# A change to a kernel

A Trainium2 kernel in Tile. Each change is traced through the code before it is run; then its result is given, and at the end why.

## The inputs

From the reference program:

~~~python
D_MODEL = 1024
BATCH = 1
SEQ = 512
DEPTH = 1
DEC_BATCH = 8
DEC_SEQ = 4
PAST_LEN = 4096
PAGE_SIZE = 128
N_META = 16
N_HEADS = 8
QK_NOPE_DIM = 64
QK_ROPE_DIM = 32
V_HEAD_DIM = 64
Q_RANK = 256
KV_RANK = 256
CONV_CH = 512
CONV_WIDTH = 31
D_FF = 2816
ROPE_THETA = 10000.0
EPS = 1e-6
Q_BLOCK = 128
ATTN_WIDTH = N_HEADS * V_HEAD_DIM
MIX_WIDTH = ATTN_WIDTH + CONV_CH
Q_HEAD_DIM = QK_NOPE_DIM + QK_ROPE_DIM
IN_COLS = Q_RANK + KV_RANK + QK_ROPE_DIM + 2 * CONV_CH
SOFTMAX_SCALE = Q_HEAD_DIM ** -0.5
kernel_name = "hybrid_mla_conformer_conv_step"
_first_inputs = setup_inputs
_narrow_inputs = setup_inputs
~~~

The reference program's inputs, by name, type and shape:

~~~text
x_prompt: float32 [1, 512, 1024]
x_sample: float32 [8, 4, 1024]
cache_kv_latent: float32 [1, 320, 128, 256]
cache_k_rope: float32 [1, 320, 128, 32]
state_conv: float32 [1, 8, 30, 512]
page_table: int32 [8, 32]
meta_tokens: float32 [16, 1024]
ffn1_norm: float32 [1, 1024]
ffn1_w_gate: float32 [1, 1024, 2816]
ffn1_w_up: float32 [1, 1024, 2816]
ffn1_w_down: float32 [1, 2816, 1024]
mix_norm: float32 [1, 1024]
w_in: float32 [1, 1024, 1568]
q_norm: float32 [1, 256]
w_uq: float32 [1, 256, 768]
kv_norm: float32 [1, 256]
w_uk: float32 [1, 256, 8, 64]
w_uv: float32 [1, 256, 8, 64]
conv_w: float32 [1, 31, 512]
conv_b: float32 [1, 512]
conv_ln_g: float32 [1, 512]
conv_ln_b: float32 [1, 512]
attn_grp_norm: float32 [1, 512]
conv_grp_norm: float32 [1, 512]
w_out: float32 [1, 1024, 1024]
ffn2_norm: float32 [1, 1024]
ffn2_w_gate: float32 [1, 1024, 2816]
ffn2_w_up: float32 [1, 1024, 2816]
ffn2_w_down: float32 [1, 2816, 1024]
final_norm: float32 [1024]
~~~

## The kernel

This version passes the check below. Parts that the changes do not touch are left out, as marked.

~~~python
from contextlib import ExitStack
import concourse.bass as bass
import concourse.tile as tile
from concourse import mybir
from concourse._compat import with_exitstack
F32 = mybir.dt.float32
F32R = mybir.dt.float32r
I32 = mybir.dt.int32
AF = mybir.ActivationFunctionType
ALU = mybir.AluOpType
AX = mybir.AxisListType
D = 1024
KD = 8
FF = 2816
NF = 22
GROUPS = (8, 7, 7)
PLAIN1 = 5
PLAIN = 4
NP = 528
NS = 32
T = NP + NS
H2 = T // 2
HP2 = NP // 2
META = 16
NQ = T - META
HQ = NQ // 2
S0 = NQ - NS
H = 8
QT = 128
CW = 31
EPS = 1e-6
SCALE = 96.0 ** -0.5
NPOOL = 320
NEG = -1.0e30
PAD = CW - 1 - META
SEG = PAD + NP
GL = SEG + 8 * (CW - 1 + 4)
NORM0 = 15.5
NORM_LAT = 2.2
RS_LAT = 4.05
LAT_LAT = 1.5
SC_LAT = 4.41
PT_LAT = 0.82
US_LAT = 4.96
UP_LAT = 0.5
CS_LAT = 1.73
CN_LAT = 8.16
AN_LAT = 3.71
TAP_PACE = 1.05
CN_WAIT = 8.0
PAGE_TIME = 6.62
AHEAD = 3
NEW_AT = 12
WORKERS = 2
PAGE_LAT = 2.04
WEIGHT_TIME = 0.0
LAST_W = 30
STEPS = "q0k1plr23ue4567"
PLAN = [c for c in STEPS if c not in "pe"]
QS_LAT = 1.23
QN_LAT = 2.12
QL_LAT = 0.96
QB_LAT = 1.7
QSPLIT = 10
BANKS = dict(mm=4, sa=2, nr=1, cv=1)
BANK_OF = dict(mm="mm", nr="nr", sa="sa", pr="mm", cv="cv")
ENDS = [0, 0, 0, 1, 0, 0, 0, 0, 1, 1, 1, 1, 1, 1, 1, 1]
C_ID = 0
C_MASK = C_ID + 128
C_SMASK = C_MASK + 128
C_END = C_SMASK + 64
P_F1 = 0
P_MIX = 8
P_Q = 16
P_KV = 18
P_AG = 20
P_CG = 24
P_F2 = 28
P_FIN = 36
P_CB = 44
P_LG = 48
P_LB = 52
P_CWT = 56
P_END = P_CWT + 4 * CW
def v2(ap):
    return ap.rearrange("p (a b) -> p a b", a=2)
# ... lines 87 to 116 left out
):
    nc = tc.nc
    PS = bass.MemoryType.PSUM
    const = ctx.enter_context(tc.tile_pool(name="const", bufs=1))
    arena = ctx.enter_context(tc.tile_pool(name="arena", bufs=8))
    tmp = ctx.enter_context(tc.tile_pool(name="tmp", bufs=8))
    wpool = ctx.enter_context(tc.tile_pool(name="wpool", bufs=3))
    small = ctx.enter_context(tc.tile_pool(name="small", bufs=2))
    dram = ctx.enter_context(tc.tile_pool(name="dram", bufs=1, space=bass.MemoryType.DRAM))
    ps_s = ctx.enter_context(tc.tile_pool(name="ps_s", bufs=1, space=PS))
    slots = {"hq": 4, "x": 8, "y": 8, "z": 5, "w": 4, "g": 4}
    def U(tag, shape, dt=F32, name="u"):
        return arena.tile(shape, dt, tag=tag, bufs=slots[tag], name=name)
    def Tm(shape=None, name="t"):
        return tmp.tile(shape or [128, T], F32, tag="t", bufs=10, name=name)
    def MM(name="mm", who="mm"):
        return [SS([128, 512], name, who) for _ in range(2)]
    turn = [t for t in BANKS for _ in range(BANKS[t])]
    def MF():
        out = []
        for _ in range(2):
            turn.append(turn.pop(0))
            out.append(ps_s.tile([128, 512], F32, tag=turn[-1], bufs=BANKS[turn[-1]], name="mm"))
        return out
    def halves(fn, dst, ps, *srcs, r=slice(0, 128), n=HQ):
        for a in range(2):
            c = slice(a * n, a * n + n)
            last = fn(dst[:, c], ps[a][r, 0:n], *(x[:, c] for x in srcs))
        return last.ins
    def SS(shape, name="ss", who="mm"):
        return ps_s.tile(shape, F32, tag=BANK_OF[who], bufs=BANKS[BANK_OF[who]], name=name)
    def v_mul(o, i, x):
        return nc.vector.tensor_tensor(out=o, in0=i, in1=x, op=ALU.mult)
    def s_copy(o, i):
        return nc.scalar.activation(out=o, in_=i, func=AF.Copy)
    def S1(name, n=1, who=""):
        return small.tile([128, n], F32, tag=f"s{n}{who if n == 1 else ''}", bufs={1: {"": 2, "a": 12}.get(who, 8), NS: 2, 256: 4}[n], name=name)
    cst = const.tile([128, C_END], F32, name="cst")
    par = const.tile([128, P_END], F32, name="par")
    ones_c = const.tile([128, 128], F32, name="ones_c")
    unit = const.tile([128, 128], F32R, name="unit")
    lowm = const.tile([128, 1], F32, name="lowm")
    hlb = const.tile([128, 4], F32, name="hlb")
    epsb = const.tile([128, 1], F32, name="epsb")
    pg_sb = const.tile([8, 32], I32, name="pg_sb")
    pr_sb = const.tile([128, 64], I32, name="pr_sb")
    ln_sb = const.tile([128, 1], I32, name="ln_sb")
    ident = cst[:, C_ID:C_ID + 128]
    def col(c):
        return par[:, c:c + 1]
    def behind(ins, *others):
        for o in others:
            if o is not None:
                tc.add_manual_dep(ins.ins, o.ins.name, mybir.DependencyInfo(
                    mybir.DependencyClass.NoSync, mybir.DependencyReason.DATA), reason="the order in which the products need them")
        return ins
    stream = []
    first_new = set()
    prepared = set()
    def add_w(ap, n):
        stream.append((ap, n))
    def add_ffn(gu, dn, apart=0, plain=NF, skip=0):
        f0 = 0
        for nf in GROUPS:
            for f in range(f0, f0 + nf):
                if f == plain:
                    first_new.add(len(stream))
                if skip <= f < plain < NF:
                    prepared.add(len(stream))
                add_w(gu[f], 2048 if f < plain else 0)
            for d in range(KD - (apart if f0 + nf == NF else 0)):
                add_w(dn[d, :, 128 * f0:128 * (f0 + nf)], 128 * nf)
            f0 += nf
# ... lines 190 to 197 left out
    add_w(w_uv_t, 1024)
    for d, e in [(d, 1) for d in range(KD)] + [(d, 0) for d in range(KD)]:
        add_w(w_out_t[d, :, 512 * e:512 * e + 512], 512)
    mixers = range(mixers[0], len(stream))
# ... lines 202 to 214 left out
    def w_dma(upto):
        while st["dma"] < min(upto, len(subs)):
            i, c0, n = subs[st["dma"]]
            if n == 0:
# ... lines 219 to 224 left out
                st["dma"] += 1
                continue
            t = wpool.tile([128, n], F32, tag="wr", bufs=3, name="wr")
            nc.sync.dma_start(out=t, in_=stream[i][0][:, c0:c0 + n])
# ... lines 229 to 231 left out
    def w_split(upto):
        while st["split"] < min(upto, len(subs)):
# ... lines 234 to 236 left out
            if n == 0:
                splits[j] = seven(*subs[j][0:2])
                st["split"] += 1
                w_dma(j + 8)
                continue
            raw = raws.pop(j)
            hi = wpool.tile([128, n], F32R, tag="wh", bufs=3, name="wh")
            lo = wpool.tile([128, n], F32R, tag="wl", bufs=3, name="wl")
            nc.scalar.activation(out=hi, in_=raw, func=AF.Copy)
            eng = nc.vector if subs[j][0] in prepared else nc.gpsimd
            eng.tensor_tensor(out=lo, in0=raw, in1=hi.bitcast(F32), op=ALU.subtract)
            splits[j] = (hi, lo)
            st["split"] += 1
            w_dma(j + (3 if subs[j][0] in mixers else 4))
    def seven(i, m):
# ... lines 252 to 254 left out
        hi = wpool.tile([128, 512], F32R, tag="wh", bufs=3, name="wh")
        lo = wpool.tile([128, 512], F32R, tag="wl", bufs=3, name="wl")
        nc.scalar.activation(out=hi, in_=w, func=AF.Copy)
        ordered = i in first_new or (i - 1 in first_new and m == 0)
        ins = nc.vector.tensor_tensor(out=lo, in0=w, in1=hi.bitcast(F32), op=ALU.subtract)
        if ordered:
            last_sum[0] = behind(ins, last_sum[0])
        if m == 0:
            raws[i, "s"] = U("y" if i in first_new else "x", [128, 512], F32, "ws")
        if m < 4:
            t = raws[i, "s"]
            out, x, y, op = [(t, a21, a22, ALU.add), (t, t, a11, ALU.subtract), (t, a12, t, ALU.subtract),
                             (a11, a11, a21, ALU.subtract)][m]
            ins = nc.vector.tensor_tensor(out=out, in0=x, in1=y, op=op)
            last_sum[0] = behind(ins, last_sum[0]) if ordered else ins
        if m == 3:
            raws.pop((i, "s"))
# ... lines 272 to 275 left out
        def __init__(self):
            self.i = st["use"]
            self.j = first_sub[self.i]
            st["use"] += 1
        def at(self, c, n=128):
            j = self.j + c // 512
            c %= 512
            w_split(j + 1)
            hi, lo = splits[j]
            return hi[:, c:c + n], lo[:, c:c + n]
        def product(self, m):
            w_split(self.j + m + 1)
            return splits[self.j + m]
        def spent(self, m):
            splits.pop(self.j + m)
            w_split(self.j + m + 4)
        def done(self, c):
            j = self.j + c // 512
            splits.pop(j)
            w_split(j + 4)
    def mm3(ps, wh, wl, xh, xl, n, first, last, m=128):
        for o, pairs in ((0, ((wh, xh), (wh, xl))), (1, ((wl, xh),))):
            for j, (w, x) in enumerate(pairs):
                for a in range(2):
                    nc.tensor.matmul(
                        out=ps[a][:m, 0:n],
                        lhsT=w,
                        rhs=x[:, a * n:(a + 1) * n],
                        start=first and o == 0 and j == 0,
                        stop=last and o == 1,
                    )
    class Ev:
        def __init__(self):
            self.at = None
            self.val = None
        def set(self, val=None, after=0.0):
            self.at = clock[0] + after
            self.val = val
        @property
        def ready(self):
            return self.at is not None and self.at <= clock[0]
    class Sleep:
        def __init__(self, us):
            self.us = us
# ... lines 320 to 323 left out
    def spawn(gen, prio):
        serial[0] += 1
        procs.append([prio, serial[0], clock[0], None, gen])
    def run():
        while procs:
            ready = []
            nxt = None
            for p in procs:
                if p[3] is not None:
                    if p[3].at is None:
                        continue
                    t = max(p[3].at, p[2])
                else:
                    t = p[2]
                if t <= clock[0]:
                    ready.append(p)
                elif nxt is None or t < nxt:
                    nxt = t
            if not ready:
                assert nxt is not None, "processes wait for each other"
                clock[0] = nxt
                continue
            p = min(ready, key=lambda q: (q[0], q[1]))
            p[3] = None
            try:
                y = next(p[4])
            except StopIteration:
                procs.remove(p)
                continue
            if isinstance(y, Ev):
                p[3] = y
            elif isinstance(y, Sleep):
                p[2] = clock[0] + y.us
            else:
                clock[0] += y
                p[2] = clock[0]
# ... lines 360 to 362 left out
    def rsqrt(ssums, oi, q, t0=0, site=0, scale=1.0, times=1.0):
        p1 = SS([128, q], "p1", "nr")
        for i, ssum in enumerate(ssums):
            for j in range(4):
                nc.tensor.matmul(
                    out=p1[32 * j:32 * j + 32, :], lhsT=ones_c[:, 0:32], rhs=ssum[:, t0 + q * j:t0 + q * j + q],
                    start=(i == 0), stop=(i == len(ssums) - 1), tile_position=(0, 32 * j),
                )
        scale *= (0.5, 2.0, 1.0)[oi]
        r = tmp.tile([128, 3, q], F32, tag="r", bufs=1, name="r")
        r0, r1, rx = (r[:, i] for i in range(3))
        if times != 1.0:
            newton3(p1, r0, r1, rx, scale, times)
        else:
            newton(p1, r0, r1, scale)
        nc.vector.tensor_copy(out=r1.bitcast(F32R), in_=r0)
        rr = tmp.tile([128, q], F32R, tag="rr", bufs=1, name="rr")
        last_rsqrt[0] = nc.vector.scalar_tensor_tensor(out=rr, in0=r1, scalar=lowm[:, 0:1], in1=r0, op0=ALU.mult, op1=ALU.add)
        return rr
    def newton3(p1, r0, r1, rx, scale=1.0, times=1.0):
        x = rx
        i = r1.bitcast(I32)
        nc.vector.tensor_scalar(out=x, in0=p1, scalar1=scale, scalar2=EPS, op0=ALU.mult, op1=ALU.add)
        nc.vector.tensor_scalar(out=i, in0=x.bitcast(I32), scalar1=1, scalar2=None, op0=ALU.logical_shift_right)
        nc.vector.tensor_scalar(out=r0.bitcast(I32), in0=i, scalar1=-1.0, scalar2=1597463007.0, op0=ALU.mult, op1=ALU.add)
        for n in range(3):
            f = times if n == 2 else 1.0
            nc.vector.tensor_tensor(out=r1, in0=x, in1=r0, op=ALU.mult)
            nc.vector.scalar_tensor_tensor(out=r1, in0=r1, scalar=-0.5 * f, in1=r0, op0=ALU.mult, op1=ALU.mult)
            nc.vector.scalar_tensor_tensor(out=r0, in0=r1, scalar=1.5 * f, in1=r0, op0=ALU.add, op1=ALU.mult)
    def newton(p1, r0, r1, scale=1.0):
        nc.scalar.activation(out=r0, in_=p1, func=AF.Sqrt, scale=scale, bias=epsb[:, 0:1])
        nc.vector.reciprocal(out=r0, in_=r0)
        nc.vector.scalar_tensor_tensor(out=r1, in0=p1, scalar=EPS / scale, in1=r0, op0=ALU.add, op1=ALU.mult)
        nc.vector.scalar_tensor_tensor(out=r1, in0=r1, scalar=-0.5 * scale, in1=r0, op0=ALU.mult, op1=ALU.mult)
        nc.vector.scalar_tensor_tensor(out=r0, in0=r1, scalar=1.5, in1=r0, op0=ALU.add, op1=ALU.mult)
    def warm(n):
        ps = SS([128, 128], "warm")
        for _ in range(n):
            nc.tensor.matmul(out=ps, lhsT=ones_c, rhs=ones_c, start=True, stop=True)
    def spread(rb, r0, site=0):
        q = r0.shape[-1]
        for j in range(4):
            r = slice(32 * j, 32 * j + 2)
            p2 = SS([128, q], "p2", "nr" if site in (2, 3) else ("cv", "sa", "sa", "nr")[j] if site in (1, 6, 7) else ("cv", "nr")[j % 2])
            nc.tensor.matmul(out=p2, lhsT=unit[r], rhs=r0[r], start=True, stop=True, tile_position=(32 * j, 0))
            if j % 2 == 0:
                nc.scalar.activation(out=rb[:, q * j:q * j + q], in_=p2, func=AF.Copy)
            else:
                nc.vector.tensor_copy(out=rb[:, q * j:q * j + q], in_=p2)
    def rsqrt_proc(get_ssum, oi, ev, n=NQ, site=0, scale=1.0, times=1.0):
        q = n // 4
        r0 = rsqrt(get_ssum(), oi, q, 0, site, scale, times)
        yield 0.3
        yield Sleep(RS_LAT)
        rb = tmp.tile([128, n], F32, tag="rb", bufs=2, name="rb")
        spread(rb, r0, site)
        yield 0.95
        ev.set(rb)
    def rsqrt_after(us, get_ssum, oi, n, site):
        ev = Ev()
        def norm():
            yield Sleep(us)
            yield from rsqrt_proc(get_ssum, oi, ev, n, site)
        spawn(norm(), 0)
        return ev
    def square(part, after=None):
        sq = Tm([128, part.shape[-1]], "sq")
        behind(nc.scalar.activation(out=sq, in_=part, func=AF.Square), after)
        return sq
    def accumulate(s, part, after=None, lo=None):
        sq = square(part, after)
        if s is not None:
            behind(nc.vector.tensor_tensor(out=sq, in0=s, in1=sq, op=ALU.add), lo)
        return sq
    hs = [None] * 4
    def hk(k):
        return hs[k // 2][:, k % 2]
    class Split:
        def __init__(self, gain, n):
            self.g = gain
            self.n = n
            self.x = [None] * KD
            self.ssum = None
            self.ev = None
        def feed(self, k, square=True):
            xk = U("x", [128, 2, self.n], F32R, "xs")
            fed = nc.scalar.activation(out=xk[:, 0], in_=hk(k), func=AF.Copy, scale=col(self.g + k))
            self.lo = nc.vector.scalar_tensor_tensor(
                out=xk[:, 1], in0=hk(k), scalar=col(self.g + k), in1=xk[:, 0].bitcast(F32), op0=ALU.mult, op1=ALU.subtract
            )
            self.x[k] = xk
            if square:
                self.square(k)
            return fed
        def square(self, k, after=None):
            self.ssum = accumulate(self.ssum, hk(k), after, self.lo if after is not None else None)
            if k == KD - 1 and self.g != P_FIN:
                self.ev = rsqrt_after(NORM0 if self.g == P_F1 else NORM_LAT, lambda: [self.ssum], 0, self.n, {P_F1: 0, P_MIX: 1, P_F2: 7}[self.g])
    class Evict:
        def __init__(self, ev, most=2):
            self.ev = ev
            self.most = most
            self.q = []
        def add(self, fn):
            self.q.append(fn)
            self.flush()
        def flush(self):
            if self.ev.ready:
                for fn in self.q:
                    fn()
                self.q = []
        def room(self):
            self.flush()
            if len(self.q) >= self.most:
                yield self.ev
                self.flush()
        def drain(self):
            if self.q:
                yield self.ev
                self.flush()
    anchors = []
    def late(inst):
        tc.add_manual_dep(inst.ins, (anchors.pop(0) if len(anchors) > 1 else anchors[0]).name, mybir.DependencyInfo(
            mybir.DependencyClass.Sync, mybir.DependencyReason.DATA), reason="not before the mixers come near")
        return inst
    class Combos:
        def __init__(self, xs):
            self.xs = xs
            self.n = xs.n // 2
            self.tag = "w" if xs.n == T else "hq"
            self.at = {}
            self.sums = [{} for _ in range(4)]
        def split(self, k, names, src, tag, after=None):
            t = U(tag, [128, 2, src.shape[-1]], F32R, "xc")
            nc.scalar.activation(out=t[:, 0], in_=src, func=AF.Copy)
            behind(nc.vector.tensor_tensor(out=t[:, 1], in0=src, in1=t[:, 0].bitcast(F32), op=ALU.subtract), after)
            for i, name in enumerate(names):
                c = slice(i * self.n, i * self.n + self.n)
                self.at[name, k] = t[:, 0, c], t[:, 1, c]
        def steps(self):
            n = self.n
            for k in range(4):
                x, sums = {}, self.sums[k]
                def norm(i, k=k, x=x):
                    x[i] = Tm([128, 2 * n], "xn")
                    nc.vector.scalar_tensor_tensor(out=x[i], in0=hk(k + 4 * i), scalar=col(self.xs.g + k + 4 * i),
                                                   in1=self.xs.ev.val, op0=ALU.mult, op1=ALU.mult)
                def add(i, j, a, b, op=ALU.subtract, x=x, sums=sums):
                    if i not in sums:
                        sums[i] = Tm([128, 2, n], "xt")
                    nc.vector.tensor_tensor(out=sums[i][:, j], in0=a(), in1=b(), op=op)
                def b(i, j, x=x):
                    return lambda: x[i][:, j * n:j * n + n]
                def t(i, j, sums=sums):
                    return lambda: sums[i][:, j]
# ... lines 519 to 527 left out
        def last(self, k, tag="x"):
            self.split(k, ["t3", "t4"], self.sums[k].pop(1).rearrange("p a b -> p (a b)"), tag, last_sum[0])
    def seven_unit(w, cb, n, hid):
        def bank():
            turn.append(turn.pop(0))
            return ps_s.tile([128, n], F32, tag=turn[-1], bufs=BANKS[turn[-1]], name="mm")
        def mm(m, ps, name, first):
            wh, wl = w.product(m)
            for k in range(4):
                xh, xl = cb.at[name, k]
                c = slice(128 * k, 128 * k + 128)
                for j, (w_, x) in enumerate(((wh, xh), (wh, xl), (wl, xh))):
                    nc.tensor.matmul(out=ps, lhsT=w_[:, c], rhs=x, start=first and k == 0 and j == 0, stop=k == 3 and j == 2,
                                     skip_group_check=True)
                yield 0.376
            w.spent(m)
        def snap(src):
            s = Tm([128, n], "sn")
            nc.scalar.activation(out=s, in_=src, func=AF.Copy)
            return s
        def add(out, a, b):
            nc.vector.tensor_tensor(out=out, in0=a, in1=b, op=ALU.add)
        b1, b2, b3 = bank(), bank(), bank()
        g = Tm([128, 2 * n], "gu")
        yield from mm(0, b1, "b11", True)
        s1 = snap(b1)
        yield from mm(1, b2, "t1", True)
        s5 = snap(b2)
        yield from mm(2, b1, "t2", False)
# ... lines 557 to 562 left out
        s5 = None
        yield from mm(5, b3, "b21", True)
        add(g[:, 0:n], b3, s1)
        s1 = b3 = None
        last_silu[0] = nc.scalar.activation(out=g, in_=g, func=AF.Silu)
        yield from mm(6, b1, "t4", False)
        hv = Tm([128, 2 * n], "hv")
        for a, ps in ((0, b1), (1, b2)):
            c = slice(a * n, a * n + n)
            nc.vector.tensor_tensor(out=hv[:, c], in0=g[:, c], in1=ps, op=ALU.mult)
        x = U("y", [128, 2, 2 * n], F32R, "hid")
        nc.scalar.activation(out=x[:, 0], in_=hv, func=AF.Copy)
        behind(nc.vector.tensor_tensor(out=x[:, 1], in0=hv, in1=x[:, 0].bitcast(F32), op=ALU.subtract), last_sum[0])
        hid.append(x)
    def ffn(xs, hook, tail=None, plain=NF):
# ... lines 578 to 583 left out
        for gi, nf in enumerate(GROUPS):
            hid = []
            for f in range(nf):
                f_all += 1
                if f_all > plain:
                    yield from ev.drain()
                    xs.x = None
                    yield from seven_unit(Weights(), cb, n, hid)
                    continue
                gu = []
                w = Weights()
                pair = [MF()]
                for kh in range(2):
                    for j in range(2):
# ... lines 598 to 600 left out
                        for k in range(4 * kh, 4 * kh + 4):
                            mm3(pair[j], *w.at(1024 * kh + 512 * j + 128 * (k % 4)), xs.x[k][:, 0], xs.x[k][:, 1], n,
                                k == 0, k == KD - 1)
                            yield 0.715
                            ev.flush()
                            if plain < NF and xs.ev.ready:
                                if cb is None:
                                    cb = Combos(xs)
                                    steps = cb.steps()
                                if k % 3 < 2 and (step := next(steps, None)) is not None:
                                    step()
                                if f_all == plain and kh == 1 and j == 0 and k > 4:
                                    cb.last(k - 4, "x")
                        w.done(1024 * kh + 512 * j)
                    if f_all == plain:
                        for k in range(4 * kh, 4 * kh + 4):
                            xs.x[k] = None
                def evict(pair=pair, gu=gu, w=w):
                    for j in range(2):
                        t = Tm([128, 2 * n], "gu")
                        halves(v_mul, t, pair[j], xs.ev.val, n=n)
                        if j == 0:
                            last_silu[0] = nc.scalar.activation(out=t, in_=t, func=AF.Silu)
                        gu.append(t)
                    x = U("y", [128, 2, 2 * n], F32R, "hid")
                    hv = Tm([128, 2 * n], "hv")
                    nc.vector.tensor_tensor(out=hv, in0=gu[0], in1=gu[1], op=ALU.mult)
                    nc.scalar.activation(out=x[:, 0], in_=hv, func=AF.Copy)
                    eng = nc.vector if w.i in prepared else nc.gpsimd
                    eng.tensor_tensor(out=x[:, 1], in0=hv, in1=x[:, 0].bitcast(F32), op=ALU.subtract)
                    hid.append(x)
                ev.add(evict)
            yield from ev.drain()
            if gi == len(GROUPS) - 1:
                xs.x = cb = None
                table = nc.scalar.activation(out=S1("first"), in_=epsb, func=AF.Sqrt)
                tc.add_manual_dep(table.ins, last_silu[0].ins.name, mybir.DependencyInfo(
                    mybir.DependencyClass.NoSync, mybir.DependencyReason.DATA), reason="not before the last table is done with")
            for d in range(KD):
                if tail is not None and gi == len(GROUPS) - 1:
                    if d == 0:
                        ends = tail.load(128 * nf)
                    elif d == KD - 2:
                        yield from tail.run(ends, hid)
                        break
                ps = MF()
                w = Weights()
                for i in range(nf):
                    mm3(ps, *w.at(128 * i), hid[i][:, 0], hid[i][:, 1], n, i == 0, i == nf - 1)
                    if i % 4 == 3 or i == nf - 1:
                        w.done(128 * i)
                    yield 0.715
                last = halves(lambda o, i, x: nc.vector.scalar_tensor_tensor(
                    out=o, in0=i, scalar=0.5, in1=x, op0=ALU.mult, op1=ALU.add), hk(d), ps, hk(d), n=n)
                if gi > 0 and xs.n == T:
                    anchors.append(last)
                if gi == len(GROUPS) - 1:
                    hook(d)
    def proj(src, m=128, t0=0):
        w = Weights()
        ps = MM()
        for k in range(KD):
            mm3(ps, *w.at(m * k, m), src.x[k][:, 0, t0:T], src.x[k][:, 1, t0:T], (T - t0) // 2, k == 0, k == KD - 1, m)
            if (m * k + m) % 512 == 0:
                w.done(m * k)
            if k < KD - 1:
                yield 0.715
        return ps
    def latent_tile(src, ev, c, j, t0=0):
        yield from ev.room()
        ps = yield from proj(src, 128, t0)
        ev.add(lambda: halves(v_mul, c[:, j], ps, src.ev.val[:, t0:T], n=(T - t0) // 2))
        yield 0.715
    def latent_finish(c, gain, done):
        s = [square(c[:, j]) for j in range(2)]
        yield Sleep(LAT_LAT)
        ev = Ev()
        n = c.shape[-1]
        yield from rsqrt_proc(lambda: s, 1, ev, n, 2 if gain == P_Q else 3)
        s = None
        hi = U("z", [128, 2, n], F32R, "lh")
        lo = U("z", [128, 2, n], F32R, "ll")
        for j in range(2):
            nc.vector.scalar_tensor_tensor(
                out=c[:, j], in0=c[:, j], scalar=col(gain + j), in1=ev.val, op0=ALU.mult, op1=ALU.mult
            )
            nc.scalar.activation(out=hi[:, j], in_=c[:, j], func=AF.Copy)
            nc.vector.tensor_tensor(out=lo[:, j], in0=c[:, j], in1=hi[:, j].bitcast(F32), op=ALU.subtract)
        done.set((hi, lo), 4.0)
# ... lines 690 to 695 left out
    def acc(ct):
        return acc2[ct // 2][:, ct % 2]
    zs = []
    def conv_half(src, ev, j):
        yield from ev.room()
        ps = yield from proj(src)
        def evict():
            z = Tm(name="z")
            if j == 1:
                halves(v_mul, z, ps, src.ev.val, n=H2)
                nc.scalar.activation(out=z, in_=z, func=AF.Tanh, scale=0.5)
            else:
                halves(lambda o, i, x: nc.vector.scalar_tensor_tensor(out=o, in0=i, scalar=0.5, in1=x, op0=ALU.mult, op1=ALU.mult),
                       z, ps, src.ev.val, n=H2)
            zs.append(z)
        ev.add(evict)
        yield 0.715
    def conv_gate(ev, ct):
        yield from ev.drain()
        g = U("g", [128, GL], F32, "glu")
        seg = g[:, SEG:GL].rearrange("p (b s) -> p b s", b=8)
        nc.gpsimd.memset(g[:, 0:PAD], 0.0)
        late(nc.sync.dma_start(out=seg[:, :, 0:CW - 1], in_=state_t[:, ct]))
        nc.vector.scalar_tensor_tensor(
# ... lines 720 to 730 left out
    def scaled(a, gain, r, out=None):
        out = a if out is None else out
        nc.vector.scalar_tensor_tensor(out=out, in0=a, scalar=col(gain), in1=r, op0=ALU.mult, op1=ALU.mult)
        return out
    def split(a, eng, tag):
        o = U(tag, [128, 2, NQ], F32R, "mix")
        nc.scalar.activation(out=o[:, 0], in_=a, func=AF.Copy)
        eng.tensor_tensor(out=o[:, 1], in0=a, in1=o[:, 0].bitcast(F32), op=ALU.subtract)
        return o[:, 0], o[:, 1]
    def conv_proc():
        last_tap = None
        for ct in range(4):
# ... lines 743 to 750 left out
            for b in range(0, 8, 4):
                x = seg[:, b:b + 4, 0:4]
                x = bass.AP(tensor=x.tensor, offset=x.offset, ap=[*x.ap, [1, CW]])
                t = Tm([128, 4, 4, CW], "win")
                nc.gpsimd.tensor_tensor(out=t, in0=x, in1=taps.unsqueeze(1).unsqueeze(1).to_broadcast([128, 4, 4, CW]),
                                        op=ALU.mult)
                nc.vector.tensor_reduce(out=asm[:, b:b + 4], in_=t, op=ALU.add, axis=AX.X)
                t = None
            nc.vector.tensor_scalar(out=a[:, S0:NQ], in0=a[:, S0:NQ], scalar1=col(P_CB + ct), scalar2=None, op0=ALU.add)
            ps = SS([128, S0], "cacc", "cv")
            for tp in range(CW):
                w = col(P_CWT + ct * CW + tp)
                if tp == 0:
                    first_tap = nc.vector.tensor_scalar(out=ps, in0=g[:, 0:S0], scalar1=w, scalar2=col(P_CB + ct),
                                                        op0=ALU.mult, op1=ALU.add)
                    if last_tap is not None:
                        tc.add_manual_dep(first_tap.ins, last_tap.ins.name, mybir.DependencyInfo(
# ... lines 768 to 771 left out
                yield Sleep(TAP_PACE)
            nc.scalar.activation(out=a[:, 0:S0], in_=ps, func=AF.Copy)
            ps = None
            glu[ct] = None
            conv_sum(ct)
        spawn(conv_tail(), 0)
    def conv_sum(ct):
        if ct == 1:
            csum[0] = U("g", [128, NQ], F32, "cs")
            nc.gpsimd.tensor_tensor(out=csum[0], in0=acc(0), in1=acc(1), op=ALU.add)
        elif ct > 1:
            nc.gpsimd.tensor_tensor(out=csum[0], in0=csum[0], in1=acc(ct), op=ALU.add)
# ... lines 784 to 821 left out
    qlat = const.tile([128, 2, 2, 128], F32, name="qlat")
    qbd = const.tile([128, 2, 128], F32, name="qbd")
    kr = const.tile([64, T], F32, name="kr")
# ... lines 825 to 827 left out
    ccs = const.tile([128, 2, NS], F32, name="ccs")
    ot = [None, None]
    o_acc = [const.tile([128, 256], F32, name=f"o_acc{g}") for g in range(2)]
# ... lines 831 to 833 left out
    NCHUNK = 16
    last_page = [None]
    def load_chunk(i, after=None):
# ... lines 837 to 839 left out
        rope = small.tile([128, 2, 128], F32, tag="rope", bufs=AHEAD + 1, name="rope")
        tiles = [U("w" if i % 3 == 0 and i <= LAST_W else "y", [128, 2, 512], F32, "page") for _ in range(4)]
        for pg in range(2):
# ... lines 843 to 854 left out
            for b in range(4):
                last_page[0] = nc.sync.dma_start(out=tiles[b][:, pg], in_=pool_c[bass.ds(vals[b], 1)].rearrange("o p c -> p (o c)")).ins
                if after is not None and pg == 0:
                    tc.add_manual_dep(last_page[0], after.name, mybir.DependencyInfo(mybir.DependencyClass.Sync, mybir.DependencyReason.DATA), reason="slots")
# ... lines 859 to 880 left out
        rope, tiles, _ = chunks[i]
# ... lines 882 to 891 left out
    def chunk_pt(p):
        pt = SS([128, 2, 128], "pt", "sa")
        for pg in range(2):
            nc.tensor.transpose(out=pt[:, pg], in_=p[:, 128 * pg:128 * pg + 128], identity=ident)
        pts = S1("pts", 256)
        nc.scalar.activation(out=pts, in_=pt.rearrange("p a b -> p (a b)"), func=AF.Copy)
        return pts
    def chunk_pv(i, pts, al):
        g = i // NCHUNK
        _, tiles, _ = chunks.pop(i)
# ... lines 902 to 911 left out
    def add_o(g, ob, al):
        if al is None:
            nc.vector.tensor_copy(out=o_acc[g], in_=ob)
        else:
            nc.vector.scalar_tensor_tensor(out=o_acc[g], in0=o_acc[g], scalar=al[:, 0:1], in1=ob, op0=ALU.mult, op1=ALU.add)
# ... lines 917 to 936 left out
    def sample_end(g, done):
        rl = S1("rl", 1, "a")
        nc.vector.reciprocal(out=rl, in_=l_run[g])
        nc.vector.tensor_scalar(out=o_acc[g], in0=o_acc[g], scalar1=rl[:, 0:1], scalar2=None, op0=ALU.mult)
        yield Sleep(1.2)
        ps = SS([128, 2, 128], "ot", "sa")
        for kk in range(2):
            nc.tensor.transpose(out=ps[:, kk], in_=o_acc[g][:, 128 * kk:128 * kk + 128], identity=ident)
        ot[g] = Tm([128, 2, 128], "ot")
        nc.scalar.activation(out=ot[g], in_=ps, func=AF.Copy)
        yield 0.45
        done.set(None, 0.8)
# ... lines 949 to 1009 left out
    at = [None, None]
    kp, vt = [None] * 4, [None] * 3
    def keys(j):
        return (0, META) if j == 0 else (META + QT * (j - 1), QT)
    def v_of(j, hd):
        r = slice(32 * (hd % 2), 32 * (hd % 2) + META) if j == 0 else slice(0, QT)
        c = 64 * (hd // 2) if j == 0 else 64 * hd
        return vt[j // 2][r, j % 2, c:c + 64]
# ... lines 1018 to 1054 left out
    def unit_scores(i, qp, p, t):
        nk = META + QT * (t + 1)
        out = []
        rl = small.tile([QT, 2, 64], F32, tag=f"dgl{i}", bufs=1, name="rl")
# ... lines 1059 to 1111 left out
    def unit_pv(p, t, ptss, rl):
        if at[p // 2] is None:
            at[p // 2] = U("z", [128, 2, NQ], F32, "at")
        ps = SS([128, QT], "po", "pr")
        for j in range(t + 2):
            for o in range(2):
                nc.tensor.matmul(out=ps[64 * o:64 * o + 64], lhsT=v_of(j, 2 * p + o),
                                 rhs=ptss[0][32 * o:32 * o + META] if j == 0 else ptss[1][o][:, j - 1],
                                 start=(j == 0), stop=(j == t + 1), tile_position=(32 * o if j == 0 else 0, 64 * o))
        nc.vector.tensor_tensor(out=at[p // 2][:, p % 2, QT * t:QT * t + QT], in0=ps, in1=rl, op=ALU.mult)
# ... lines 1122 to 1135 left out
    hscr = dram.tile([128, KD, NQ], F32, name="hscr")
    def main():
# ... lines 1138 to 1178 left out
        def queries():
            qc = lat["q"] = U("z", [128, 2, NQ], F32, "qc")
            for j in range(2):
                yield from latent_tile(mix, ev, qc, j, META)
            yield from ev.drain()
            spawn(sample_latent(qc[:, :, S0:NQ]), 0)
            for i in range(1, AHEAD):
                load_chunk(i)
# ... lines 1187 to 1239 left out
        def latents(j):
            if j == 0:
                lat["c"] = U("z", [128, 2, T], F32, "cc")
            yield from latent_tile(mix, ev, lat["c"], j)
        def prompt_latent():
            yield from ev.drain()
            spawn(latent_finish(lat.pop("q")[:, :, 0:S0], P_Q, q_ev), 0)
        def rotary():
            yield from ev.room()
            ps = yield from proj(mix, 64)
            yield 0.715
            ta, tb, t0 = Tm(name="ta"), Tm(name="tb"), Tm(name="t0")
            halves(v_mul, t0[0:64], ps, mix.ev.val[0:64], r=slice(0, 64), n=H2)
            nc.vector.tensor_tensor(out=ta[32:64], in0=t0[0:32], in1=sinT[0:32], op=ALU.mult)
            nc.vector.tensor_tensor(out=tb[32:64], in0=t0[32:64], in1=cosT[32:64], op=ALU.mult)
            nc.vector.tensor_tensor(out=kr[32:64], in0=ta[32:64], in1=tb[32:64], op=ALU.add)
            nc.vector.tensor_copy(out=krs, in_=kr[32:64, NP:T])
            nc.sync.dma_start(out=kr_t, in_=kr[32:64])
        qp = []
        def prompt_queries():
            for _ in range(4):
                qp.append(U("hq", [128, 2, S0], F32, "qp"))
                nc.gpsimd.memset(qp[-1][0:32, 1], 0.0)
            if not q_ev.ready:
                yield q_ev
# ... lines 1265 to 1267 left out
            def uq(w, c0):
                ps = MM()
                for k in range(2):
                    mm3(ps, *w.at(512 * k + c0), qh[:, k], ql[:, k], n, k == 0, k == 1)
                return ps
# ... lines 1273 to 1281 left out
            for j in range(2):
                ps = uq(w, 128 * j)
                t1 = Tm([128, S0], "t1")
                halves(v_mul, t1, ps, cosT[:, META:NP], n=n)
                yield 1.35
                ps = uq(w, 256 + 128 * j)
                t2 = Tm([128, S0], "t2")
                halves(v_mul, t2, ps, sinT[:, META:NP], n=n)
                for i in range(4):
                    hd = 4 * j + i
                    r0 = slice(32 * i, 32 * i + 32)
                    dst = qp[hd // 2][64:96, 0] if hd % 2 == 0 else qp[hd // 2][32:64, 1]
                    nc.gpsimd.tensor_tensor(out=dst, in0=t1[r0], in1=t2[r0], op=ALU.add)
                yield 1.35
            w.done(0)
            w.done(512)
        def latents_end():
            yield from ev.drain()
            spawn(latent_finish(lat["c"], P_KV, c_ev), 0)
            spawn(latents_out(), 0)
        def latents_out():
# ... lines 1303 to 1305 left out
            for j in range(2):
                nc.sync.dma_start(out=kv_t[:, j], in_=cc[:, j])
            ps = SS([32, 256], "cn")
            for kk in range(2):
                nc.tensor.transpose(out=ps[:, 128 * kk:128 * kk + 128], in_=cc[:, kk, NP:T], identity=ident)
            nc.vector.tensor_copy(out=cn, in_=ps)
            nc.vector.tensor_copy(out=ccs, in_=cc[:, :, NP:T])
# ... lines 1313 to 1335 left out
        def attn_norm():
            for e in p_done + [s_done]:
                yield e
            s = [square(at[j // 2][:, j % 2]) for j in range(4)]
            yield Sleep(AN_LAT)
            ev = Ev()
            yield from rsqrt_proc(lambda: s, 2, ev, site=6)
            s = None
            for j in range(4):
                mix_a.append(split(scaled(at[j // 2][:, j % 2], P_AG + j, ev.val), nc.vector, "y"))
            at[0] = at[1] = None
            a_ev.set(None, 2.0)
        spawn(attn_norm(), 0)
        def out_half(parts):
            ps = MM()
            w = Weights()
            for i in range(4):
                mm3(ps, *w.at(128 * i), *parts[i], HQ, i == 0, i == 3)
                if i == 3:
                    w.done(0)
                yield 0.715
            halves(lambda o, i, x: nc.vector.tensor_tensor(out=o, in0=i, in1=x, op=ALU.add), hk(d), ps, hk(d))
        yield conv_done
        yield w_free
        for j in range(4):
            hs[j] = U("w", [128, 2, NQ], F32, "h")
            nc.sync.dma_start(out=hs[j], in_=hscr[:, 2 * j:2 * j + 2, :])
        for d in range(KD):
            yield from out_half(conv_out)
        yield a_ev
        f2 = Split(P_F2, NQ)
        for d in range(KD):
            yield from out_half(mix_a)
            f2.feed(d)
        for i in range(4):
            conv_out[i] = None
        mix_a.clear()
        qp.clear()
        cosT = sinT = None
        fin = Split(P_FIN, NQ)
        class Tail:
            def load(self, n):
                raw = [U("x", [128, n], F32, "er") for _ in range(2)]
                out = []
                for i in range(2):
                    nc.sync.dma_start(out=raw[i], in_=f2_d[KD - 2 + i, :, 128 * NF - n:])
                for i in range(2):
                    hi, lo = U("x", [128, n], F32R, "eh"), U("x", [128, n], F32R, "el")
                    nc.scalar.activation(out=hi, in_=raw[i], func=AF.Copy)
                    nc.gpsimd.tensor_tensor(out=lo, in0=raw[i], in1=hi.bitcast(F32), op=ALU.subtract)
                    out.append((hi, lo))
                return out
            def run(self, ends, hid):
                hg = Tm([128, 2, HQ], "hg"), U("x", [128, 3, HQ], F32, "hg")
                for a in range(2):
                    for k in range(2):
                        nc.scalar.activation(out=hg[a][:, k], in_=hk(k)[:, a * HQ:a * HQ + HQ], func=AF.Copy, scale=col(P_FIN + k))
                ps = [[SS([128, HQ], "mm") for _ in range(2)] for _ in range(2)]
                steps = [self.norm(a, ps[a], hg[a]) for a in range(2)]
                nf = len(hid)
                for a in range(2):
                    for i in range(2):
                        wh, wl = ends[i]
                        for f in range(nf):
                            w = slice(128 * f, 128 * f + 128)
                            for j, (w_, x) in enumerate(((wh, 0), (wh, 1), (wl, 0))):
                                nc.tensor.matmul(out=ps[a][i], lhsT=w_[:, w], rhs=hid[f][:, x, a * HQ:(a + 1) * HQ],
                                                 start=(f == 0 and j == 0), stop=(f == nf - 1 and j == 2))
                            if a == 1 and (i, f) in ((0, 4), (1, 3)):
                                next(steps[0])
                            yield 0.36
                        h = hk(KD - 2 + i)[:, a * HQ:a * HQ + HQ]
                        nc.vector.scalar_tensor_tensor(out=h, in0=ps[a][i], scalar=0.5, in1=h, op0=ALU.mult, op1=ALU.add)
                        sq = Tm([128, HQ], "sq")
                        nc.scalar.activation(out=sq, in_=h, func=AF.Square)
                        self.sq = getattr(self, "sq", []) + [sq]
                        if a == 1 and i == 0:
                            nc.scalar.activation(out=hg[1][:, 2], in_=h, func=AF.Copy, scale=col(P_FIN + KD - 2))
                for a in ENDS:
                    next(steps[a], None)
            def norm(self, a, ps, hg):
                c = slice(a * HQ, a * HQ + HQ)
                r0 = rsqrt([fin.ssum[:, c]] + self.sq[2 * a:2 * a + 2], 0, HQ // 4)
                yield
                rb = Tm([128, HQ], "rb")
                spread(rb, r0)
                y = Tm([128, 2, HQ], "y")
                nc.gpsimd.tensor_tensor(out=y, in0=hg[:, 0:2], in1=rb.unsqueeze(1).to_broadcast([128, 2, HQ]), op=ALU.mult)
                nc.scalar.dma_start(out=y_t[:, 0:2, c], in_=y)
                yield
                for k in range(2, KD):
                    if k % 2 == 0:
                        y = Tm([128, 2, HQ], "y")
                    if k == 6 and a == 1:
                        nc.gpsimd.tensor_tensor(out=y[:, 0], in0=hg[:, 2], in1=rb, op=ALU.mult)
                        yield
                        continue
                    ins = nc.vector.scalar_tensor_tensor(out=y[:, k % 2], in0=hk(k)[:, c], scalar=col(P_FIN + k), in1=rb,
                                                         op0=ALU.mult, op1=ALU.mult)
                    if a == 0 and k >= 4:
                        tc.add_manual_dep(ins.ins, last_rsqrt[0].ins.name, mybir.DependencyInfo(
                            mybir.DependencyClass.NoSync, mybir.DependencyReason.DATA), reason="the last norm comes first")
                    if k % 2 == 1:
                        nc.sync.dma_start(out=y_t[:, k - 1:k + 1, c], in_=y)
                    yield
        yield from ffn(f2, fin.square, Tail(), PLAIN)
    nc.vector.memset(ones_c, 1.0 / 512)
    warm(14)
    nc.vector.memset(epsb, EPS)
    first = S1("first")
    nc.scalar.activation(out=first, in_=epsb, func=AF.Sqrt)
    nc.sync.dma_start(out=par, in_=params)
    nc.vector.tensor_scalar(out=unit, in0=ones_c, scalar1=512.0, scalar2=None, op0=ALU.mult)
    nc.vector.memset(lowm, -1.0)
    for j in range(4):
        nc.vector.memset(lowm[32 * j:32 * j + 1], 0.0)
    nc.vector.tensor_scalar(out=hlb, in0=par[:, P_LB:P_LB + 4], scalar1=0.5, scalar2=None, op0=ALU.mult)
    spawn(main(), 5)
    run()
_OUT_SHAPES = [(128, KD, NQ), (128, 2, T), (32, T), (128, 4, CW - 1), (128, 4, 8, CW - 1)]
def _constants():
    import numpy as np
    c = np.zeros((128, C_END), np.float32)
    c[:, C_ID:C_ID + 128] = np.eye(128, dtype=np.float32)
    half = 16
    inv = np.float32(10000.0) ** (-np.arange(half, dtype=np.float32) / np.float32(half))
    pos = np.concatenate([np.arange(NP), np.tile(4096 + np.arange(4), 8)]).astype(np.float32)
    ang = (pos[None, :] * inv[:, None]).astype(np.float32)
    cos, sin = np.cos(ang), np.sin(ang)
    rot = np.stack([np.tile(np.concatenate([cos, cos]), (4, 1)), np.tile(np.concatenate([-sin, sin]), (4, 1))], axis=1)
    i = np.arange(128)
    c[:, C_MASK:C_MASK + 128] = np.where(i[None, :] <= i[:, None], 0.0, NEG)
    row_b, row_s = i // 32, i % 4
    t = np.arange(NS)
    for g in range(2):
        ok = (t[None, :] // 4 == (4 * g + row_b)[:, None]) & (t[None, :] % 4 <= row_s[:, None])
        c[:, C_SMASK + NS * g:C_SMASK + NS * g + NS] = np.where(ok, 0.0, NEG)
    return c, rot
def _layout(inputs):
    import numpy as np
    a = {k: np.asarray(v) for k, v in inputs.items()}
    def rows(w, n):
        return w.reshape(n, 128, -1).transpose(1, 0, 2)
    def vec(v):
        return v.reshape(-1, 128).T
    consts, rot = _constants()
    x = np.concatenate([a["meta_tokens"], a["x_prompt"][0], a["x_sample"].reshape(NS, D)])
    out = {"x_t": x.T.reshape(KD, 128, T).transpose(1, 0, 2), "consts": consts, "rope_t": rot}
    par = [vec(a["ffn1_norm"][0]), vec(a["mix_norm"][0]), vec(a["q_norm"][0]), vec(a["kv_norm"][0]),
           vec(a["attn_grp_norm"][0]), vec(a["conv_grp_norm"][0]), vec(a["ffn2_norm"][0]), vec(a["final_norm"]),
# ... lines 1486 to 1488 left out
    for n in ("1", "2"):
        gu = np.stack([a[f"ffn{n}_w_gate"][0], a[f"ffn{n}_w_up"][0]])
        gu = gu.reshape(2, KD, 128, NF, 128).transpose(3, 0, 2, 1, 4)
        gu = gu.reshape(NF, 2, 128, 2, 512).transpose(0, 2, 3, 1, 4)
        out[f"f{n}_gu"] = gu.reshape(NF, 128, 2048)
        dn = a[f"ffn{n}_w_down"][0].reshape(NF, 128, KD, 128).transpose(2, 1, 0, 3)
        out[f"f{n}_d"] = dn.reshape(KD, 128, NF * 128)
    w_in = a["w_in"][0]
    swap = np.r_[16:32, 0:16]
    order = [w_in[:, 0:128], w_in[:, 128:256], w_in[:, 256:384], w_in[:, 384:512]]
    for ct in range(4):
        order += [w_in[:, 544 + 128 * ct:672 + 128 * ct], w_in[:, 1056 + 128 * ct:1184 + 128 * ct]]
    out["w_in_t"] = np.stack([rows(w, KD).reshape(128, KD * 128) for w in order])
    wr = w_in[:, 512:544]
    out["w_r_t"] = rows(np.concatenate([wr[:, swap], wr], axis=1), KD).reshape(128, KD * 64)
    uq = a["w_uq"][0].reshape(256, H, 96)
    nope = uq[:, :, 0:64].reshape(256, 512)
# ... lines 1506 to 1511 left out
    out["w_uv_t"] = rows(a["w_uv"][0].reshape(256, 512), 2).reshape(128, 1024)
    out["w_out_t"] = a["w_out"][0].reshape(KD, 128, KD, 128).transpose(2, 1, 0, 3).reshape(KD, 128, KD * 128)
    c = a["cache_kv_latent"][0]
    ct = c.transpose(0, 2, 1).reshape(NPOOL, 2, 128, 128).transpose(0, 2, 1, 3).reshape(NPOOL, 128, 256)
# ... lines 1516 to 1524 left out
_INS = ["x_t", "consts", "rope_t", "params", "f1_gu", "f1_d", "f2_gu", "f2_d", "w_in_t", "w_r_t", "w_uq_t", "w_uk_t", "w_ukT",
        "w_uv_t", "w_out_t", "pool_c", "pool_r", "state_t", "pages", "pages_rep", "lane"]
def kernel(**inputs):
# ... lines 1528 to 1533 left out
    for name in _INS:
        arrays[f"in_{name}"] = laid[name]
        args.append(nc.dram_tensor(f"in_{name}", laid[name].shape, mybir.dt.from_np(laid[name].dtype), kind="ExternalInput").ap())
    for i, shape in enumerate(_OUT_SHAPES):
        args.append(nc.dram_tensor(f"out_{i}", shape, F32, kind="ExternalOutput").ap())
    with tile.TileContext(nc, schedule_with_timeline_sim=True) as tc:
        kernel_body(tc, *args)
    r = run_bass_kernel_spmd(nc, [arrays], core_ids=[0])
# ... lines 1542 to 1552 left out
~~~

## The check

Each version is built for the chip and then run in the instruction-level simulator with its race detector on. The run must end, and the outputs must be finite and agree with the reference within bounds. A version can fail by a data race, a semaphore race, a deadlock, NaN or inf, wrong values, a read of memory that it has not written, or a refusal by the build. The simulator fills memory that was never written with NaN and refuses most reads of bytes that still belong to an earlier tile. Tile gives a tile its slot at its first write; tiles of one tag take their slots in the order in which the code first writes them, while other ready work may be reordered; a deadlock over slots is found when the kernel is built.

## Change 1, to the kernel above

~~~diff
--- before.py
+++ after.py
@@ -156,6 +156,7 @@
     ones_c = const.tile([128, 128], F32, name="ones_c")
     unit = const.tile([128, 128], F32R, name="unit")
     lowm = const.tile([128, 1], F32, name="lowm")
+    quad = const.tile([128, 4], F32, name="quad")
     hlb = const.tile([128, 4], F32, name="hlb")
     epsb = const.tile([128, 1], F32, name="epsb")
     pg_sb = const.tile([8, 32], I32, name="pg_sb")
@@ -410,6 +411,14 @@
                 nc.scalar.activation(out=rb[:, q * j:q * j + q], in_=p2, func=AF.Copy)
             else:
                 nc.vector.tensor_copy(out=rb[:, q * j:q * j + q], in_=p2)
+    def spread_once(r0, who):
+        q = r0.shape[-1]
+        rd = tmp.tile([128, 4, q], F32R, tag="t", bufs=10, name="rd")
+        nc.vector.tensor_tensor(out=rd, in0=r0.bitcast(F32).unsqueeze(1).to_broadcast([128, 4, q]),
+                                in1=quad.unsqueeze(2).to_broadcast([128, 4, q]), op=ALU.mult)
+        p2 = SS([128, 4 * q], "p2", who)
+        nc.tensor.matmul(out=p2, lhsT=unit, rhs=rd.rearrange("p j q -> p (j q)"), start=True, stop=True)
+        return p2
     def rsqrt_proc(get_ssum, oi, ev, n=NQ, site=0, scale=1.0, times=1.0):
         q = n // 4
         r0 = rsqrt(get_ssum(), oi, q, 0, site, scale, times)
@@ -638,7 +647,7 @@
                     mybir.DependencyClass.NoSync, mybir.DependencyReason.DATA), reason="not before the last table is done with")
             for d in range(KD):
                 if tail is not None and gi == len(GROUPS) - 1:
-                    if d == 0:
+                    if d == 2:
                         ends = tail.load(128 * nf)
                     elif d == KD - 2:
                         yield from tail.run(ends, hid)
@@ -1386,7 +1395,7 @@
                     out.append((hi, lo))
                 return out
             def run(self, ends, hid):
-                hg = Tm([128, 2, HQ], "hg"), U("x", [128, 3, HQ], F32, "hg")
+                hg = [Tm([128, 2, HQ], "hg") for _ in range(2)]
                 for a in range(2):
                     for k in range(2):
                         nc.scalar.activation(out=hg[a][:, k], in_=hk(k)[:, a * HQ:a * HQ + HQ], func=AF.Copy, scale=col(P_FIN + k))
@@ -1409,16 +1418,15 @@
                         sq = Tm([128, HQ], "sq")
                         nc.scalar.activation(out=sq, in_=h, func=AF.Square)
                         self.sq = getattr(self, "sq", []) + [sq]
-                        if a == 1 and i == 0:
-                            nc.scalar.activation(out=hg[1][:, 2], in_=h, func=AF.Copy, scale=col(P_FIN + KD - 2))
                 for a in ENDS:
                     next(steps[a], None)
             def norm(self, a, ps, hg):
                 c = slice(a * HQ, a * HQ + HQ)
                 r0 = rsqrt([fin.ssum[:, c]] + self.sq[2 * a:2 * a + 2], 0, HQ // 4)
                 yield
+                p2 = spread_once(r0, ("cv", "sa")[a])
                 rb = Tm([128, HQ], "rb")
-                spread(rb, r0)
+                nc.scalar.activation(out=rb, in_=p2, func=AF.Copy)
                 y = Tm([128, 2, HQ], "y")
                 nc.gpsimd.tensor_tensor(out=y, in0=hg[:, 0:2], in1=rb.unsqueeze(1).to_broadcast([128, 2, HQ]), op=ALU.mult)
                 nc.scalar.dma_start(out=y_t[:, 0:2, c], in_=y)
@@ -1426,11 +1434,7 @@
                 for k in range(2, KD):
                     if k % 2 == 0:
                         y = Tm([128, 2, HQ], "y")
-                    if k == 6 and a == 1:
-                        nc.gpsimd.tensor_tensor(out=y[:, 0], in0=hg[:, 2], in1=rb, op=ALU.mult)
-                        yield
-                        continue
-                    ins = nc.vector.scalar_tensor_tensor(out=y[:, k % 2], in0=hk(k)[:, c], scalar=col(P_FIN + k), in1=rb,
+                    ins = nc.vector.scalar_tensor_tensor(out=y[:, k % 2], in0=hk(k)[:, c], scalar=col(P_FIN + k), in1=p2,
                                                          op0=ALU.mult, op1=ALU.mult)
                     if a == 0 and k >= 4:
                         tc.add_manual_dep(ins.ins, last_rsqrt[0].ins.name, mybir.DependencyInfo(
@@ -1447,8 +1451,10 @@
     nc.sync.dma_start(out=par, in_=params)
     nc.vector.tensor_scalar(out=unit, in0=ones_c, scalar1=512.0, scalar2=None, op0=ALU.mult)
     nc.vector.memset(lowm, -1.0)
+    nc.vector.memset(quad, 0.0)
     for j in range(4):
         nc.vector.memset(lowm[32 * j:32 * j + 1], 0.0)
+        nc.vector.memset(quad[32 * j:32 * j + 2, j:j + 1], 1.0)
     nc.vector.tensor_scalar(out=hlb, in0=par[:, P_LB:P_LB + 4], scalar1=0.5, scalar2=None, op0=ALU.mult)
     spawn(main(), 5)
     run()
~~~

### Trace

1. The hunks, in order.
 - New const tile `quad`, [128, 4] fp32, 16 B of data per partition.
 - New helper `spread_once`: an F32R tile `rd` [128, 4, q] under tag "t", one product into a PSUM tile `p2` [128, 4q], tag chosen by `who`.
 - `tail.load` moves from d == 0 to d == 2 (tag "x").
 - `hg` becomes two `Tm` tiles (tag "t") instead of one `Tm` and one "x" tile.
 - The copy into `hg[1][:, 2]` is dropped.
 - `norm` calls `spread_once` with "cv" for a = 0 and "sa" for a = 1, and ScalarE copies `p2` into `rb`.
 - The GpSimd branch for k == 6, a == 1 goes; the Vector products take `in1=p2`.
 - Setup: `quad` is zeroed, then rows 32j and 32j+1 of column j become 1.

2. Who writes `quad` before `spread_once` reads it? `nc.vector.memset(quad, 0.0)` writes all 512 elements, then four memsets write [32j:32j+2, j:j+1], starting at partitions 0, 32, 64 and 96. The overlap is on one tile, so Tile orders it, and all of this is traced before `run()`. Closed.

3. Is the single product the same function as four small ones? HQ = 544/2 = 272, so q = 68. In `rsqrt`, partitions 32j to 32j+31 of `p1` hold the sums of columns 68j to 68j+67. `lowm` is 0 at row 32j and -1 elsewhere: `rr` holds rounded r0 at row 32j and r0 - r1, the low part, at row 32j+1. The old code summed just those two rows.
 Now rd[p, j, :] = rr[p, :] * quad[p, j]. For j = 0 rows 0 and 1 survive, for j = 2 rows 64 and 65, for j = 3 rows 96 and 97. `unit` is 512 * (1/512) = 1 everywhere, so `p2[m, 68j + s]` is high plus low of block j on every m. The other rows add 0 times a finite value: all 128 rows of `rr` are written, from a positive mean plus EPS. Multiplying by 1 leaves a rounded F32R value as it is. The values agree.

4. Are the operands legal? `rd` is written as F32R by a Vector op from two SBUF inputs, both starting at partition 0, so the quadrant hazard does not arise. Both matmul operands are F32R, with K = 128 and M = 128; N = 272 and 272 * 4 = 1088 B fit one 2048 B bank. The Vector product has `hk(k)` in SBUF and `p2` in PSUM: one PSUM tensor, within the limit of one that the Trainium skill's PSUM page gives. GpSimd reads `hg` and `rb`, both SBUF; `p2` never reaches it. Closed.

5. Can ScalarE's copy of `p2` meet the Vector reads of it in one bank? The PSUM page says that even two reads by different engines in one bank and quadrant collide. Both are accesses to the same tile, and Tile's bank tracking serializes any same-bank pair of two engines within a tensor. The matmul's write is a true dependency for both. The two `p2` tiles have different tags, hence different banks. Closed by that tracking.

6. Do the PSUM slots run out? Tail `ps` takes four "mm" tiles, `p1` takes "nr", `p2` takes "cv" (one buffer) and "sa" (two). Earlier `MF` tiles rotate over all these tags, but their last readers, the `halves` calls, are traced before the tail. Could a tile be held only because a variable still names it? A release depends on a tile's accessors. In `norm` for a = 0, `r0` (tag "rr", one buffer) is still named when a = 1 allocates the next `rr`; its readers are then all already traced, now the `rd` multiplication. The long-lived `p2` of a = 0 holds "cv" through k = 7, and no later allocation asks for "cv". Closed.

7. Does tag "t" (10 slots) deadlock? Counting tiles with uses still to come, in traced order:
 - start of `run`: `fin.ssum` 1, `hg` 2, total 3;
 - two `sq` of a = 0: 5;
 - first `next(steps[0])` ends those two: 3;
 - `sq` of a = 1, i = 0: 4;
 - second `next`: `rd` makes 5 and ends at its matmul; `rb` 5, `y` 6; then `hg[0]`, `rb` and `y` end: 3;
 - the last `sq` makes 4, and a pair `y` 5;
 - `rsqrt` of a = 1 ends the sum and two squares; its `rd`, `rb` and `y` stay below that peak.
 The peak is 6 of 10. The widest new tile, `hg`, is 2176 B against the 2240 B of a default `Tm`, so the slot does not grow. Closed.

8. Do the generators still step in the right order? For a = 0 two `next` calls happen inside the products. `ENDS` then gives 0,0,0: k = 2, 3, 4; 1: `rsqrt` of a = 1; 0,0,0: k = 5, 6, 7; 0: the end. Eight 1s give the spread, k = 2 to 7, and the end. Removing the `continue` keeps one yield per k. The NoSync edge for k = 4 names a = 0's own `rr`; for k = 5 to 7 it names a = 1's, already traced and not dependent on those products. No cycle.

9. Is k = 6, a = 1 now correct? It reads `hk(6)[:, 272:544]`, written in place by the a = 1, i = 0 residual, scaled by `col(P_FIN + 6)` and `p2`. That is what the removed copy and GpSimd product gave. Both halves of `y` are written before the k = 7 DMA.

10. Does moving `tail.load` break anything? `ends` is set at d = 2 and first used at d = 6. The six "x" tiles fit eight slots; `xs.x = cb = None` precedes the d loop, and the old readers are traced. `hg` no longer asks for a seventh. The raw DMAs read `f2_d`, an input. Left-out `w_dma` lines decide its prefetch pace; the load's own data edges are printed.

11. Space: growth is `quad` alone, 16 B plus any padding. The total cannot be formed because pool allocations are left out.

12. Weighing: the riskiest new access is the shared `p2` read by ScalarE and then the Vector engine for up to six products. It closes by Tile's same-bank serialization and by "cv" and "sa" having no later claimant. No fault was found; the change should pass, with a small residue for the unseen space total.

Verdict before the run: it passes the check (chance of passing: 89 in 100).

### Result

The version passed the check.

## Why change 1 passed

A near version deadlocked:

~~~text
DeadlockException: Deadlock detected!
Tile p1_15244 (needed by I-15245, InstMatmult from kernel.py::368) is waiting for a slot of tag 'nr' of pool 'ps_s' (bufs=1); all of that tag's slots are held by p2_15219.
If the tiles on a line above must be live at the same time, raise bufs= for their tag or give some of them another tag.
  line 1545, in kernel: with tile.TileContext(nc, schedule_with_timeline_sim=True) as tc:
~~~

From that version to this one:

~~~diff
--- before.py
+++ after.py
@@ -412,10 +412,10 @@
             else:
                 nc.vector.tensor_copy(out=rb[:, q * j:q * j + q], in_=p2)
-    def spread_once(r0):
+    def spread_once(r0, who):
         q = r0.shape[-1]
         rd = tmp.tile([128, 4, q], F32R, tag="t", bufs=10, name="rd")
         nc.vector.tensor_tensor(out=rd, in0=r0.bitcast(F32).unsqueeze(1).to_broadcast([128, 4, q]),
                                 in1=quad.unsqueeze(2).to_broadcast([128, 4, q]), op=ALU.mult)
-        p2 = SS([128, 4 * q], "p2", "nr")
+        p2 = SS([128, 4 * q], "p2", who)
         nc.tensor.matmul(out=p2, lhsT=unit, rhs=rd.rearrange("p j q -> p (j q)"), start=True, stop=True)
         return p2
@@ -1425,5 +1425,5 @@
                 r0 = rsqrt([fin.ssum[:, c]] + self.sq[2 * a:2 * a + 2], 0, HQ // 4)
                 yield
-                p2 = spread_once(r0)
+                p2 = spread_once(r0, ("cv", "sa")[a])
                 rb = Tm([128, HQ], "rb")
                 nc.scalar.activation(out=rb, in_=p2, func=AF.Copy)
~~~

The weak place is the long life of `p2`. The change drops `spread`'s evictions and feeds `in1=p2` to the products for k = 2 to 7, so each `p2` holds its PSUM slot until its k = 7 product.

`ENDS` steps a = 0 through k = 4, then steps a = 1 once, then runs a = 0's k = 5 to 7. That one step allocates `p1` in tag "nr", which has one buffer. In the near version `SS([128, 4 * q], "p2", "nr")` had put a = 0's `p2` there. The message names that pair: `p1_15244` waits and `p2_15219` holds "nr".

The code closes the circle. The slot frees only after the k = 5 to 7 reads, and under `a == 0 and k >= 4` those have an edge to `last_rsqrt[0]`, by then the `rr` of a = 1, which needs that very `p1`.

Here `("cv", "sa")[a]` puts a = 0's `p2` in "cv". "nr" then holds only a = 0's `p1`, last read in `newton`, so the second `p1` can start. Nothing later claims "cv". The deciding rule, that a slot is held until the tile's last reader, comes from the message together with the code.

On a chip. No chip run of this version is shown, and a pass in the simulator leaves that open.

The trace in hindsight. The forecast was right. Step 6 decided it: a = 0's `p2` keeps "cv" through k = 7 and no later allocation asks for it. Step 8 supplied the other half, that the edge of k = 5 to 7 names a = 1's `rr`, which does not depend on those products. Neither spelled out that the same life in "nr" would close a cycle with the second `p1`.

Recounted: q = 68, `p2` 1088 B, a peak of 6 of 10 "t" slots, six "x" tiles of eight, and eight closing steps of a = 1.

Step 10 rested partly on the left-out lines of `w_dma`, and step 11 on unprinted allocations; the pass settles both for this build.

To carry over. When an eviction copy is dropped and a PSUM tile is read directly by later work, list every allocation of its tag traced before its last reader, and check whether manual edges make those readers wait for that allocation.
